# A change to a kernel

A Trainium2 kernel in raw Bass. Each change is traced through the code before it is run; then its result is given, and at the end why.

## The inputs

From the reference program:

~~~python
D_MODEL = 1024
BATCH = 1
SEQ = 1024
DEPTH = 1
CTX_LEN = 256
GRID_W = 64
D_MIX = D_MODEL
D_LRU = D_MIX // 2
LRU_BLOCKS = 8
LRU_BLOCK_W = D_LRU // LRU_BLOCKS
CONV_W = 4
LRU_C = 8.0
GLA_HEADS = 4
D_GLA_V = D_MIX - D_LRU
D_GLA_K = D_GLA_V // 2
GLA_DK = D_GLA_K // GLA_HEADS
GLA_DV = D_GLA_V // GLA_HEADS
GATE_RANK = 16
GATE_TAU = 16.0
GLA_CHUNK = 64
N_EXPERTS = 32
TOP_K = 4
D_EXPERT = D_MODEL
SWIGLU_LIMIT = 7.0
SWIGLU_ALPHA = 1.702
MOE_BLOCK = 128
N_MOD = 6
DEEPNORM_ALPHA = (2.0 * DEPTH) ** 0.25
DEEPNORM_BETA = (8.0 * DEPTH) ** -0.25
LN_EPS = 1e-5
RMS_EPS = 1e-6
SPLIT_SIZES = (D_LRU, D_LRU, D_GLA_K, D_GLA_K, D_GLA_V, D_GLA_V, GATE_RANK)
D_IN = sum(SPLIT_SIZES)
SPLIT_POINTS = tuple(sum(SPLIT_SIZES[:i + 1]) for i in range(len(SPLIT_SIZES) - 1))
kernel_name = "hymba_rglru_gla_moe_dit_layer"
f32 = jnp.float32
~~~

The reference program's inputs, by name, type and shape:

~~~text
x: float32 [1, 1024, 1024]
c: float32 [1, 1024]
ctx: float32 [1, 256, 1024]
c_ctx: float32 [1024]
w_ada: float32 [1, 1024, 6144]
b_ada: float32 [1, 6144]
w_in: float32 [1, 1024, 2576]
conv_w: float32 [1, 4, 512]
conv_b: float32 [1, 512]
lru_wa: float32 [1, 2, 8, 64, 64]
lru_ba: float32 [1, 2, 512]
lru_wx: float32 [1, 2, 8, 64, 64]
lru_bx: float32 [1, 2, 512]
lru_lam: float32 [1, 2, 512]
gla_wa: float32 [1, 2, 16, 256]
gla_ba: float32 [1, 2, 256]
gla_norm_g: float32 [1, 512]
w_out: float32 [1, 1024, 1024]
ln1_g: float32 [1, 1024]
ln1_b: float32 [1, 1024]
w_router: float32 [1, 1024, 32]
b_router: float32 [1, 32]
w_gate: float32 [1, 32, 1024, 1024]
b_gate: float32 [1, 32, 1024]
w_up: float32 [1, 32, 1024, 1024]
b_up: float32 [1, 32, 1024]
w_down: float32 [1, 32, 1024, 1024]
b_down: float32 [1, 32, 1024]
ln2_g: float32 [1, 1024]
ln2_b: float32 [1, 1024]
~~~

## The kernel

This version passes the check below. Parts that the changes do not touch are left out, as marked.

~~~python
import math
from contextlib import ExitStack
import concourse.bass as bass
from concourse import mybir
ALU = mybir.AluOpType
ACT = mybir.ActivationFunctionType
AX_X = mybir.AxisListType.X
F32 = mybir.dt.float32
I32 = mybir.dt.int32
U32 = mybir.dt.uint32
P = 128
BANK = 512
ds = bass.ds
class Chain:
    def __init__(self, eng, sem):
        self.eng, self.sem, self.n = eng, sem, 0
    def link(self, ins):
        self.n += 1
        ins.then_inc(self.sem, 1)
        self.eng.wait_ge(self.sem, self.n)
def layer(nc, x, c, ctx, c_ctx, w_ada, b_ada, w_in, conv_w, conv_b, lru_wa, lru_ba, lru_wx, lru_bx,
          lru_lam, gla_wa, gla_ba, gla_norm_g, w_out, ln1_g, ln1_b, w_router, b_router, w_gate,
          b_gate, w_up, b_up, w_down, b_down, ln2_g, ln2_b, out):
    SEQ, D = x.shape[1], x.shape[2]
# ... lines 25 to 28 left out
    KD = D // P
    NT, NTC = SEQ // P, CTX // P
    D_LRU = conv_w.shape[2]
    JL = D_LRU // P
# ... lines 33 to 38 left out
    NE, TOPK = w_router.shape[2], 4
# ... lines 40 to 42 left out
    HT, QR = 64, 32
    QW = D // 4
# ... lines 45 to 49 left out
    GUP, DNP = 8, 4
    NC = 8
    J_TYP, J_ORD, J_E, J_FIRST, J_LIVE, J_NJ, J_STORED, J_THREE = range(8)
    TROWS = OUTER * INNER + 4
# ... lines 54 to 60 left out
    with ctxs:
        def sb(name, shape, dt=F32):
            return ctxs.enter_context(nc.sbuf_tensor(name, shape, dt))
        def sem(name):
            return ctxs.enter_context(nc.semaphore(name))
        ident = sb("ident", [P, P])
# ... lines 67 to 76 left out
        tab = sb("tab", [1, NC * TROWS], I32)
# ... lines 78 to 81 left out
        def reg(off, *shape):
            n = 1
            for s in shape:
                n *= s
            assert off + n <= AW
            v = arena[:, off:off + n]
            if len(shape) == 2:
                v = v.rearrange("p (a b) -> p a b", a=shape[0])
            if len(shape) == 3:
                v = v.rearrange("p (a b c) -> p a b c", a=shape[0], b=shape[1])
            if len(shape) == 4:
                v = v.rearrange("p (a b c d) -> p a b c d", a=shape[0], b=shape[1], c=shape[2])
            return v
        O_YT, O_XL, O_QT, O_KT, O_V, O_AL, O_U, O_L, O_W, O_Z = (
            0, 8192, 13312, 15360, 17920, 23040, 24320, 34560, 39680, 42752)
        YT = reg(O_YT, KD, SEQ)
        XL = reg(O_XL, JL, L)
# ... lines 99 to 102 left out
        wada1 = [reg(off, 2, 4 * BANK) for off in (0, 4096, O_U, O_U + 4096)]
# ... lines 104 to 106 left out
        arow1 = ada_flat[:, 2048:2048 + BANK]
        prow = reg(O_L, P)
        xin = reg(O_QT, NT + NTC, D)
        uT = reg(O_U, KD, L)
        wv = reg(4096, KD, BANK)
# ... lines 112 to 114 left out
        lH = YT[:, 0:JL]
        gelu_ = reg(O_L + 4096, 2, BANK)
# ... lines 117 to 127 left out
        wout = reg(O_XL, KD, D)
        O_X1 = 24576
        X1 = reg(O_X1, NT, D)
        o = O_X1 + 8192
        xres = reg(o, 2, D); o += 2048
        ybuf = reg(o, 2, D); o += 2048
        h2b = reg(o, 2, D); o += 2048
# ... lines 135 to 140 stand in the diff
        OH = reg(o, NT, TOPK, NE); o += 1024
        Mx = reg(o, NT, NE); o += 256
        Mc = reg(o, NT, NE); o += 256
        lgt = reg(o, NT, NE); o += 256
# ... lines 145 to 148 left out
        iot = reg(o, NE); o += 32
        assert o <= AW
        o = O_X1 + 8192 + 2048
        tmpO = reg(o, NT, TOPK, NE); o += 1024
        Gx = reg(o, NT, NE); o += 256
        rt = reg(o, 16, NE); o += 512
# ... lines 155 to 158 left out
        assert o <= O_X1 + 8192 + 6144
        slot_is = reg(O_X1, NT, TOPK, P)
        job_is = reg(O_X1 + 4096, NT, TOPK, JOBS, 2)
# ... lines 162 to 180 left out
        tabc = small[:, 32:32 + NC].bitcast(I32)
# ... lines 182 to 189 left out
        ring = [reg(2048 * q, 2, D) for q in range(GUP + DNP)]
        o = O_X1 + 8192
        xg = reg(o, D); o += 1024
        xT = reg(o, KD, P); o += 1024
        gb = reg(o, D); o += 1024
        ub = reg(o, D); o += 1024
        sg = reg(o, D); o += 1024
        aT = reg(o, KD, P); o += 1024
        yb = reg(o, D); o += 1024
# ... lines 199 to 205 stand in the diff
        psall = ctxs.enter_context(nc.psum_tensor("psall", [P, 8 * BANK], F32))
        ps = [psall[:, i * BANK:(i + 1) * BANK] for i in range(8)]
        psG, psU = psall[:, 0:2 * BANK], psall[:, 2 * BANK:4 * BANK]
        psT, psY = psall[:, 4 * BANK:6 * BANK], psall[:, 6 * BANK:8 * BANK]
        FULL = [(0, P, 0, 0, D)]
        HALF = [(HT * j, HT * j + HT, 0, BANK * j, BANK) for j in range(2)]
        QUARTER = [(QR * j, QR * j + QR, BANK, QW * j, QW) for j in range(4)]
        JOB_KINDS = {4: (FULL, 0, D), 3: (HALF + QUARTER, 0, BANK + QW), 2: (HALF, 0, BANK), 1: (QUARTER, BANK, BANK + QW)}
        QUARTER_AT = {1: P - QR, 3: HT - QR}
# ... lines 215 to 239 left out
            sem("on_act"), sem("on_dve"), sem("on_turned"), sem("gla_done"))
        d_wout, d_ln1 = sem("d_wout"), sem("d_ln1")
        d_xres = [sem("d_xres0"), sem("d_xres1")]
        out_mm, y_gated, x1_ready, h2_ready, h2_stored, h2_turned, h2T_ready, logit_mm = (
# ... lines 244 to 249 stand in the diff
            sem("iota_ready"), sem("top_exp_in"), sem("top_exp"), sem("tab_stored"), sem("tab_ready"))
        tab_col, moe_clear = sem("tab_col"), sem("moe_clear")
# ... lines 252 to 258 stand in the diff
            sem("g_biased"), sem("sg_ready"), sem("u_clipped"), sem("ug_ready"), sem("act_ready"))
        act_turned, aT_act, aT_dve = sem("act_turned"), sem("aT_act"), sem("aT_dve")
        y_dve, y_stored, yq_stored, yb_free = sem("y_dve"), sem("y_stored"), sem("yq_stored"), sem("yb_free")
# ... lines 262 to 271 left out
        tiles = [("conv", j, j * P, P) for j in range(JL)]
# ... lines 273 to 275 left out
        tiles += [("gate", j, D_LRU + j * P, P) for j in range(JL)]
        tiles += [("g", j, CG + j * P, P) for j in range(HEADS)]
        for n, (kind, j, c0, w) in enumerate(tiles):
            if n == JL:
# ... lines 280 to 290 left out
        for lstep in range(2 * JL):
# ... lines 292 to 316 left out
        def half(ap):
# ... lines 318 to 325 left out
        def settle(eng):
            eng.sem_inc(settled, 1)
# ... lines 328 to 338 left out
        def _(sp):
# ... lines 340 to 355 left out
            for j in range(4):
                sp.dma_start(wada1[j], wada_v[:, 2 * j:2 * j + 2, 0:4 * BANK]).then_inc(d_wada[j], 16)
# ... lines 358 to 375 left out
            for d in range(2):
                for g, w in ((0, lru_wa), (1, lru_wx)):
                    for h in range(2):
                        q = (d * 2 + g) * JL
                        sp.dma_start(lruw[64 * h:64 * h + 64, q:q + JL, 64 * h:64 * h + 64],
# ... lines 381 to 383 left out
            sp.dma_start(ada_flat, b_ada[0:1, 2 * D:6 * D].partition_broadcast(P).rearrange("p a n -> p (a n)")).then_inc(d_bada, 16)
# ... lines 385 to 387 left out
            sp.dma_start(wv, win_v[:, :, CV:CV + BANK]).then_inc(d_wv, 16)
# ... lines 389 to 397 left out
            sp.dma_start(wout, w_out[0].rearrange("(k p) n -> p k n", p=P)).then_inc(d_wout, 16)
# ... lines 399 to 401 left out
            for i, v in enumerate((ln1_g, ln1_b)):
                sp.dma_start(ln1r[:, i], v.partition_broadcast(P).rearrange("p a n -> p (a n)")).then_inc(d_ln1, 16)
            sp.dma_start(wrt, w_router[0].rearrange("(k p) e -> p k e", p=P)).then_inc(d_rt, 16)
            sp.dma_start(brt, b_router.partition_broadcast(P).rearrange("p a n -> p (a n)")).then_inc(d_rt, 16)
            def gu_pieces(e, u):
                for q in range(GUP):
                    if u is not None:
                        sp.wait_ge(gu_used, GUP * u + (q + 1))
                    w_v = (w_gate, w_up)[q % 2][0].rearrange("e (q c p) n -> e q p c n", c=2, p=P)[:, q // 2]
                    sp.dma_start(ring[q], w_v[ds(e, 1)].rearrange("a p c n -> p (a c) n")).then_inc(d_gu[q], 16)
# ... lines 412 to 429 left out
            sp.dma_start(tab[0:1, :], tab_dram[0:TROWS].rearrange("a b -> (a b)").unsqueeze(0)).then_inc(tab_ready, 16)
            sp.wait_ge(tab_ready, 16)
            def dn_pieces(e, u):
                for q in range(DNP):
                    sp.wait_ge(dn_used, DNP * u + (q + 1))
# ... lines 435 to 444 stand in the diff
            bias_rows(0)
            with sp.Fori(0, OUTER) as o4:
                live = sp.value_load(tab[0:1, ds(o4 * (INNER * NC) + J_LIVE, 1)], min_val=0, max_val=1)
                with sp.If(live > 0):
                    with sp.Fori(0, INNER) as i4:
                        u = o4 * INNER + i4
                        nxt = sp.value_load(tab[0:1, ds(u * NC + (2 * NC + J_FIRST), 1)], min_val=0, max_val=1)
                        with sp.If(nxt > 0):
                            e = sp.value_load(tab[0:1, ds(u * NC + (2 * NC + J_E), 1)], min_val=0, max_val=NE - 1)
                            gu_pieces(e, u)
                            sp.wait_ge(gu_free, u + 2)
                            bias_rows(e)
                        now = sp.value_load(tab[0:1, ds(u * NC + (NC + J_FIRST), 1)], min_val=0, max_val=1)
                        with sp.If(now > 0):
                            ed = sp.value_load(tab[0:1, ds(u * NC + (NC + J_E), 1)], min_val=0, max_val=NE - 1)
# ... lines 460 to 462 left out
            njobs = sp.value_load(tab[0:1, J_NJ:J_NJ + 1], min_val=1, max_val=MAXJ)
            sp.wait_ge(dn_used, njobs * DNP + DNP)
            for i, v in enumerate((ln2_g, ln2_b)):
                sp.dma_start(ln2r[:, i], v.partition_broadcast(P).rearrange("p a n -> p (a n)")).then_inc(d_ln2, 16)
# ... lines 467 to 471 left out
                sp.dma_start(out[0, t * P:(t + 1) * P, :], fin[:, t]).then_inc(fin_stored, 16)
            sp.wait_ge(fin_stored, 16 * NT)
        def gate_up(pe, kind, u, order_, k0, k1):
# ... lines 475 to 529 stand in the diff
                    what(4)
                with eng.Else():
                    what(3)
                eng.nop()
            with eng.Else():
                with eng.If(t == 2):
                    what(2)
                with eng.If(t == 1):
                    what(1)
                eng.nop()
        def job_row(eng, regs, row):
            eng.reg_load(regs, tab[0:1, ds(row * NC, len(regs))])
        def typ_of(eng, reg):
            return eng.snap(reg, min_val=0, max_val=4)
        def ord_of(eng, reg, bounded):
            eng.reg_alu(bounded, reg, 16, ALU.max)
            return eng.snap(bounded, min_val=16, max_val=16 * NE)
        def turn(pe, src, n, first=0):
            for k in range(first, n):
                mm = pe.transpose(psT[:, k * P:(k + 1) * P], src[:, k * P:(k + 1) * P], ident[:, :])
            return mm
        @block.tensor
        def _(pe):
            pe.wait_ge(const_ready, 1)
            pe.wait_ge(d_par, 16 * 10)
            pe.transpose(ps[0][:, 0:NPAR], prow[0:NPAR, :], ident[0:NPAR, 0:NPAR]).then_inc(par_turned, 1)
            pe.wait_ge(cs_ready, 1)
            for k in range(KD):
                if k % 2 == 0:
                    pe.wait_ge(d_wada[k // 2], 16)
                for j in range(4):
                    mm = pe.matmul(ps[1][32 * j:32 * j + 2, :], csil[:, k, :], wada1[k // 2][:, k % 2, j * BANK:(j + 1) * BANK],
                                   start=(k == 0), stop=(k == KD - 1), skip_group_check=True)
            mm.then_inc(ada_used, 1)
            def turn_ada():
                pe.wait_ge(arow1_ready, 4)
                for q in range(2 * KD):
                    j, m = q // 4, q % 4
                    r = slice(32 * j, 32 * j + 2)
                    mm = pe.transpose(ps[j][:, 2 * m:2 * m + 2], arow1[r, m * P:(m + 1) * P], ident[r, r])
                mm.then_inc(arow1_out, 1)
            n = 0
            for grp, (t0, t1) in enumerate(((0, 4), (4, 8), (8, 10))):
                pe.wait_ge(d_x[grp], 16)
                for k in range(KD):
# ... lines 575 to 578 left out
                    for i, t in enumerate(range(t0, t1)):
                        mm = pe.transpose(ps[4 + n % 4][:, i * P:(i + 1) * P], xin[:, t, k * P:(k + 1) * P], ident[:, :])
# ... lines 581 to 584 left out
            def decay_logits(pr, d):
# ... lines 586 to 589 left out
                else:
                    pe.wait_ge(adarow_done, NADA)
                    pe.wait_ge(lru_sig, 12 * JL)
# ... lines 593 to 597 left out
            for what, i in plan:
# ... lines 599 to 611 left out
                if what == "ada":
# ... lines 613 to 617 left out
                    pe.wait_ge(lru_sig, min(3 * i + 3, 12 * JL))
# ... lines 619 to 677 left out
            def outputs(pr, T):
# ... lines 679 to 681 left out
                for h in range(2):
                    for d in range(2):
                        pe.matmul(o_at(T, h), gSc[:, T % 2, h, d, :],
                                  V[:, T, (2 * pr + h) * DV:(2 * pr + h + 1) * DV], start=(d == 0), stop=False,
                                  skip_group_check=True)
                for d in range(2):
                    for c, h in ((0, 0), (1, 1), (0, 1), (1, 0)):
                        ch = 2 * T + c
                        mm = pe.matmul(o_at(T, h)[64 * c:64 * c + 64], gQ[pr][64 * h:64 * h + 64, d, ch * CH:(ch + 1) * CH],
                                       gS[64 * h:64 * h + 64, d, slot(order[d].index(ch)), :], start=False,
                                       stop=(d == 1), skip_group_check=True)
# ... lines 693 to 700 left out
            def turn_outputs(pr):
                for T in range(NT):
# ... lines 703 to 705 left out
                    for h in range(2):
                        mm = pe.transpose(o_at(T, h), gN[:, T, h, :], ident[:, :])
# ... lines 708 to 726 left out
            def ranks(T):
                pe.wait_ge(sel_ready, T + 1)
                if T:
                    pe.matmul(ps[7][:, T * NE:(T + 1) * NE], ones[:, :], Mc[:, T - 1, :], start=True, stop=False,
# ... lines 731 to 743 stand in the diff
                        mm = pe.matmul(ps[2 * (t % 2) + s][:, :], YT[:, k, t * P:(t + 1) * P],
                                       wout[:, k, s * BANK:(s + 1) * BANK], start=False, stop=(k == KD - 1))
                    mm.then_inc(out_mm, 1)
            def turn_rows(T):
                pe.wait_ge(h2_ready, T + 1)
                if T >= 1:
                    pe.wait_ge(h2T_ready, 2 * T)
                for k in range(KD):
                    mm = pe.transpose(ps[4 + k // 4][:, (k % 4) * P:(k % 4 + 1) * P],
# ... lines 753 to 776 stand in the diff
                if t < NT:
                    out_gla(t)
# ... lines 779 to 785 stand in the diff
            pe.matmul(ps[7][:, NT * NE:(NT + 1) * NE], ones[:, :], Mc[:, NT - 1, :], start=True, stop=True,
                      skip_group_check=True).then_inc(rank_mm, 1)
            for T in range(NT):
# ... lines 789 to 795 left out
            for parts, h, r in ((HALF, 1, HT), (QUARTER, 2, QUARTER_AT[1]), (QUARTER, 3, QUARTER_AT[3])):
                for p0, p1, _, _, _ in parts:
                    mm = pe.matmul(ps[1][p0:p1, 2 * JOBS * (h - 1):2 * JOBS * h], ident[:, r:r + p1 - p0],
                                   rows2[:, 0, :, :].rearrange("p j a -> p (j a)"), start=True, stop=True,
                                   skip_group_check=True)
# ... lines 801 to 810 left out
            with pe.Fori(0, OUTER) as o4:
                with pe.If(typ_of(pe, typ_p) + typ_of(pe, typ_c) > 0):
                    with pe.Fori(0, INNER) as i4:
# ... lines 814 to 817 left out
                        with pe.If(tp > 0):
# ... lines 819 to 824 left out
                        with pe.If(typ_of(pe, typ_n) > 0):
# ... lines 826 to 834 left out
        def _(act):
# ... lines 836 to 841 left out
            for j in (0, 2):
                act.copy(arow1[32 * j:32 * j + 2, :], ps[1][32 * j:32 * j + 2, :]).then_inc(arow1_ready, 1)
# ... lines 844 to 873 left out
            for what, i in plan:
                if what == "z":
                    if i == 0:
                        act.wait_ge(lru_done, 2 * JL)
# ... lines 878 to 887 left out
                if what in ("gate_r", "gate_i"):
# ... lines 889 to 895 left out
                    for b, (s0, s1) in enumerate(segs_all):
                        act.wait_ge(lru_mm, 3 * (2 * i + g) + b + 1)
                        act.activation((lB, lC)[g][:, s0:s1], ps[JB + b][:, 0:s1 - s0], ACT.Sigmoid,
                                       bias=par[:, (C_BA, C_BX)[g] + d * JL + j:(C_BA, C_BX)[g] + d * JL + j + 1]).then_inc(lru_sig, 1)
                elif what == "decay":
                    j, d = i // 2, i % 2
                    act.wait_ge(lru_sig, 6 * i + 6)
                    act.activation(lA, lB, ACT.Exp, scale=cl[:, d * JL + j:d * JL + j + 1]).then_inc(lru_exp, 1)
                    act.wait_ge(lru_exp, 2 * i + 1)
                    act.activation(lB, lB, ACT.Tanh, scale=ncl[:, d * JL + j:d * JL + j + 1]).then_inc(lru_exp, 1)
# ... lines 906 to 908 left out
                else:
                    kind, j, seg, n = jobs[i]
                    src = ps[i % JB]
                    if kind == "conv":
# ... lines 913 to 916 left out
                        act.activation(to, of, ACT.Identity,
                                       bias=par[:, C_CONVB + j:C_CONVB + j + 1],
                                       scale=par[:, C_CONVW + 2 * JL + j:C_CONVW + 2 * JL + j + 1]).then_inc(conv_started, 1)
                    elif by_act[i]:
                        act.wait_ge(proj_done, i + 1)
                        if kind == "v":
                            act.copy(V[:, j, :], src[:, :]).then_inc(proj_act, 1)
                        elif kind == "gate":
                            ng = 2 * j + seg[0] // BANK
                            act.wait_ge(lru_done, 2 * JL)
# ... lines 927 to 929 left out
                        else:
                            act.activation(grid_half(YT[:, JL + j], seg), half(src), ACT.Silu).then_inc(proj_act, 1)
            def keys_out(pr):
                for g, (bank, group) in enumerate(KEY_GROUPS):
# ... lines 934 to 936 left out
                    for d in sorted({d for d, _ in group}):
                        c = [i for i, (e, _) in enumerate(group) if e == d]
                        t = [group[i][1] for i in c]
                        mm = act.copy(gKT[:, d, t[0]:t[-1] + 1, :],
# ... lines 941 to 985 left out
            for T in range(NT):
# ... lines 987 to 989 left out
                act.activation(xacc[:, T % 2], X1[:, T], ACT.Copy, scale=ALPHA).then_inc(x_scaled, 1)
                if T + 1 < NT:
                    std(T + 1)
# ... lines 993 to 1000 stand in the diff
            act.wait_ge(x_swapped, 1)
            act.copy(xT.rearrange("p k n -> p (k n)"), psT).then_inc(xT_ready, 1)
            act.wait_ge(tab_ready, 16)
# ... lines 1004 to 1007 left out
            with act.Fori(0, OUTER) as o4:
                with act.If(typ_of(act, typ_p) + typ_of(act, typ_c) > 0):
                    with act.Fori(0, INNER) as i4:
                        u = o4 * INNER + i4
                        with act.If(typ_of(act, typ_p) > 0):
                            act.wait_ge(act_turned, u + 1)
                            act.copy(aT[:, 0:4].rearrange("p k n -> p (k n)"), ps[4]).then_inc(aT_act, 1)
                        with act.If(typ_of(act, typ_n) > 0):
                            act.wait_ge(x_swapped, u + 2)
                            act.copy(xT.rearrange("p k n -> p (k n)"), psT).then_inc(xT_ready, 1)
                        with act.Else():
                            act.nop().then_inc(xT_ready, 1)
                        with act.If(typ_of(act, typ_c) > 0):
# ... lines 1021 to 1029 left out
            def row_mean(T):
                act.wait_ge(row_mid, 2 * T - 1)
                act.activation(ln_neg[:, T:T + 1], ln_sum[:, T:T + 1], ACT.Copy, scale=-1.0 / D).then_inc(row_mid, 1)
# ... lines 1033 to 1036 left out
            def row_std(T):
                act.wait_ge(row_sq, T)
                act.activation(ln_std[:, T:T + 1], ln_sq[:, T:T + 1], ACT.Sqrt, scale=1.0 / D, bias=eps_ln[:, :]).then_inc(std_ready, 1)
# ... lines 1040 to 1051 left out
        def _(dve):
# ... lines 1053 to 1127 left out
            for what, i in plan:
# ... lines 1129 to 1147 left out
                if what == "z":
                    if i == 0:
                        dve.wait_ge(lru_done, 2 * JL)
# ... lines 1151 to 1186 left out
                if kind == "gate":
                    dve.wait_ge(proj_act, freed[i][1])
                    yh = grid_half(YT[:, j], seg)
                    dve.tensor_tensor(yh, yh, half(gelu_[:, (2 * j + seg[0] // BANK) % 2]), ALU.mult).then_inc(gated, 1)
# ... lines 1191 to 1225 left out
            dve.wait_ge(gated, 2 * JL)
# ... lines 1227 to 1256 left out
            def gate_outputs(pr):
                for T in range(NT):
                    dve.wait_ge(on_turned, NT * pr + 4 * (T // 4) + 4)
                    for h in range(2):
                        H = 2 * pr + h
                        yv = YT[:, JL + H].rearrange("p (r w) -> p w r", w=GRID_W)[:, 8 * T:8 * T + 8, :]
# ... lines 1263 to 1287 left out
            for T in range(NT):
                dve.tensor_scalar(gN[:, T, 1, :], o_at(T, 1),
                                  rr[:, 2 * T + 1:2 * T + 2], None, ALU.mult).then_inc(on_dve, 1)
# ... lines 1291 to 1296 stand in the diff
                    link(dve.bn_stats(st[:, 6 * s:6 * s + 6], v[:, s * BANK:(s + 1) * BANK]))
                link(dve.bn_aggr(mv, st))
                dve.nop().then_inc(var_ready, 1)
# ... lines 1300 to 1302 left out
            def select(T):
                dve.wait_ge(logit_mm, T + 1)
                dve.tensor_tensor(lgt[:, T], ps[6][:, 0:NE], brt, ALU.add).then_inc(lgt_read, 1)
# ... lines 1306 to 1309 left out
                link(dve.tensor_tensor(OH[:, T], iot.unsqueeze(1).to_broadcast([P, TOPK, NE]),
                                       ixf[:, T, 0:TOPK].unsqueeze(2).to_broadcast([P, TOPK, NE]), ALU.is_equal))
                link(dve.tensor_reduce(Mx[:, T], OH[:, T].rearrange("p k e -> p e k"), AX_X, ALU.add))
# ... lines 1313 to 1317 left out
            for t in range(NT):
# ... lines 1319 to 1329 left out
                for s in range(2):
                    q = slice(s * BANK, (s + 1) * BANK)
# ... lines 1332 to 1407 left out
            link(dve.tensor_reduce(U[:, 1:2], r(T0), AX_X, ALU.add))
            link(dve.tensor_scalar(r(T0), iot, U[:, 1:2], None, ALU.is_equal))
            for i, src in enumerate((JS, PAD, IO, I3)):
                link(dve.tensor_tensor(r(T1), r(T0), r(src), ALU.mult))
                link(dve.tensor_reduce(U[:, 3 + i:4 + i], r(T1), AX_X, ALU.add))
            link(dve.tensor_tensor(U[:, 12:13], uf, U[:, 3:4], ALU.subtract))
            link(dve.tensor_tensor(U[:, 7:8], uf, r(IJ)[:, NE - 1:NE], ALU.is_lt))
# ... lines 1415 to 1420 left out
            link(dve.tensor_scalar(tabc[:, J_E:J_E + 1], U[:, 1:2], float(NE - 1), None, ALU.min))
            link(dve.tensor_scalar(tabc[:, J_ORD:J_ORD + 1], U[:, 5:6], 1.0, 16.0, ALU.max, ALU.mult))
            link(dve.tensor_tensor(tabc[:, J_FIRST:J_FIRST + 1], U[:, 11:12], U[:, 8:9], ALU.mult))
            link(dve.tensor_copy(tabc[:, J_LIVE:J_LIVE + 1], U[:, 7:8]))
            link(dve.tensor_copy(tabc[:, J_NJ:J_NJ + 1], r(IJ)[:, NE - 1:NE]))
# ... lines 1426 to 1434 left out
            for h in range(2):
                q = slice(HT * h, HT * h + HT)
                link(dve.tensor_scalar(ids[q, 1], ids[q, 1], 2.0, float(h), ALU.mult, ALU.add))
            for h in range(4):
                q = slice(QR * h, QR * h + QR)
# ... lines 1440 to 1442 left out
            def weigh(u, kind, order_):
                parts, lo, hi = JOB_KINDS[kind]
                dve.wait_ge(y_dve, u + 1)
                if kind > 1:
                    mm = dve.tensor_copy(wcol, row_w[:, 0 if kind == 4 else 1, ds(u, 1)])
                if kind in (1, 3):
# ... lines 1449 to 1455 stand in the diff
                mm.then_inc(y_biased, 1)
                dve.wait_ge(w_now, u + 1)
                dve.wait_ge(y_biased, u + 2)
# ... lines 1459 to 1461 left out
                                                  in1=adarow[p0:p1, 3, b:b + n], op0=ALU.mult, op1=ALU.mult)
                mm.then_inc(y_dve, 1)
            def swiglu(u, kind):
# ... lines 1465 to 1471 stand in the diff
                for p0, p1, c, b, n in parts:
                    mm = dve.scalar_tensor_tensor(out=ub[p0:p1, c:c + n], in0=psU[p0:p1, c:c + n], scalar=1.0,
                                                  in1=ebias[p0:p1, 1, b:b + n], op0=ALU.add, op1=ALU.add)
                mm.then_inc(gu_free, 1)
                w = slice(lo, hi)
                dve.wait_ge(gu_free, u + 2)
# ... lines 1478 to 1490 left out
            dve.nop().then_inc(y_biased, 2)
            dve.nop().then_inc(w_now, 1)
            dve.nop().then_inc(gu_free, 1)
# ... lines 1494 to 1498 left out
            with dve.Fori(0, OUTER) as o4:
                with dve.If(typ_of(dve, typ_p) + typ_of(dve, typ_c) > 0):
                    with dve.Fori(0, INNER) as i4:
                        u = o4 * INNER + i4
                        tp = typ_of(dve, typ_p)
                        with dve.If(tp > 0):
                            dve.wait_ge(act_turned, u + 1)
                            dve.tensor_copy(aT[:, 4:8].rearrange("p k n -> p (k n)"), ps[5]).then_inc(aT_dve, 1)
                        job_row(dve, [typ_n, ord_n], u + 2)
                        order_ = ord_of(dve, ord_c, wait_c)
                        by_kind(dve, typ_of(dve, typ_c), lambda kind: swiglu(u, kind))
                        with dve.If(tp > 0):
# ... lines 1511 to 1518 left out
            for s in range(2):
                link(dve.bn_stats(st[:, 6 * s:6 * s + 6], fin[:, 0, s * BANK:(s + 1) * BANK]))
# ... lines 1521 to 1533 left out
        def _(pool):
# ... lines 1535 to 1561 left out
            for t in range(NT):
                pool.wait_ge(x1_ready, t + 1)
                if t == 0:
                    pool.iota(tokid, pattern=[[P, NT], [0, TOPK]], base=0, channel_multiplier=1).then_inc(iota_ready, 1)
                    pool.iota(ioti2, pattern=[[1, NE]], base=0, channel_multiplier=0).then_inc(iota_ready, 1)
# ... lines 1567 to 1576 left out
            def gather(col, n):
                pool.tensor_copy(gidx.bitcast(I32), tok_g[:, col]).then_inc(gidx_ready, 1)
                pool.wait_ge(gidx_ready, n)
                settle(pool)
                pool.indirect_dma_start(out=xg, out_offset=None, in_=h2_dram,
                                        in_offset=bass.IndirectOffsetOnAxis(ap=gidx, axis=0)).then_inc(xg_ready, 16)
            def scatter(u, kind):
                if kind > 1:
                    mm = pool.tensor_copy(sidx.bitcast(I32), tok_f[:, 0 if kind == 4 else 1, ds(u, 1)])
                if kind in (1, 3):
                    mm = pool.tensor_copy(sidxq.bitcast(I32), tok_f[:, 2 if kind == 1 else 3, ds(u, 1)])
                mm.then_inc(sidx_ready, 1)
                pool.wait_ge(sidx_ready, u + 1)
                settle(pool)
# ... lines 1591 to 1595 left out
                if kind == 4:
                    add_rows(sidx, slice(0, D), 1).then_inc(y_stored, 16)
                if kind == 3:
                    done = pool.value_load(tab[0:1, ds(u * NC + J_THREE, 1)], min_val=16, max_val=16 * NE)
                    add_rows(sidxq, slice(BANK, BANK + QW), 4).then_inc(yq_stored, 16)
                    pool.wait_ge(yq_stored, done)
                    settle(pool)
                if kind in (2, 3):
                    add_rows(sidx, slice(0, BANK), 2).then_inc(y_stored, 16)
                if kind == 1:
                    add_rows(sidxq, slice(BANK, BANK + QW), 4).then_inc(y_stored, 16)
            pool.wait_ge(moe_clear, 1)
            gather(slice(1, 2), 1)
            pool.wait_ge(moe_clear, 2)
            pool.wait_ge(tab_ready, 16)
            for b in range(2):
                pool.wait_ge(x_stored[b], 8 * NT)
            pool.nop().then_inc(dn_used, DNP)
            pool.nop().then_inc(yb_free, 1)
# ... lines 1615 to 1626 stand in the diff
                    with pool.Fori(0, INNER) as i4:
                        u = o4 * INNER + i4
                        t2 = pool.value_load(tab[0:1, ds(u * NC + (3 * NC + J_TYP), 1)], min_val=0, max_val=4)
                        with pool.If(t2 > 0):
# ... lines 1631 to 1643 stand in the diff
                                stored = pool.value_load(tab[0:1, ds(u * NC + J_STORED, 1)], min_val=16, max_val=16 * P)
                                pool.wait_ge(y_stored, stored)
                                settle(pool)
                            pool.nop().then_inc(yb_free, 1)
                            pool.wait_ge(y_dve, u + 2)
# ... lines 1649 to 1661 stand in the diff
        'lru_lam', 'gla_wa', 'gla_ba', 'gla_norm_g', 'w_out', 'ln1_g', 'ln1_b', 'w_router', 'b_router', 'w_gate',
        'b_gate', 'w_up', 'b_up', 'w_down', 'b_down', 'ln2_g', 'ln2_b']
def kernel(**inputs):
    import numpy as _np
# ... lines 1666 to 1678 left out
~~~

## The check

Each version is built for the chip and then run in the instruction-level simulator with its race detector on. The run must end, and the outputs must be finite and agree with the reference within bounds. A version can fail by a data race, a semaphore race, a deadlock, NaN or inf, wrong values, a read of memory that it has not written, or a refusal by the build. The simulator fills memory that was never written with NaN and refuses most reads of bytes that still belong to an earlier tile.

## Change 1, to the kernel above

~~~diff
--- before.py
+++ after.py
@@ -135,6 +135,7 @@
         h2T = reg(o, KD, P); o += 1024
         ln1r = reg(o, 2, D); o += 2048
         wrt = reg(o, KD, NE); o += 256
+        lgT, esum = reg(o, P), reg(o + P, NE)
         o += 2048
         O_RT = o
         o = O_X1 + 18432
@@ -199,7 +200,6 @@
         ebias = reg(o, 3, D); o += 3072
         assert o <= AW
         xacc = reg(16384, 2, D)
-        brow = reg(O_X1, 3 * D)[0:1, :]
         fin = reg(0, NT, D)
         ln2r = reg(8192, 2, D)
         lnx = reg(10240, 2, D)
@@ -244,6 +244,7 @@
             sem("out_mm"), sem("y_gated"), sem("x1_ready"), sem("h2_ready"), [sem("h2_stored0"), sem("h2_stored1")],
             sem("h2_turned"), sem("h2T_ready"), sem("logit_mm"))
         d_rt, sel_ready, rank_mm, lgt_read = sem("d_rt"), sem("sel_ready"), sem("rank_mm"), sem("lgt_read")
+        part_mm, part_ready = sem("part_mm"), sem("part_ready")
         list_in, list_mm, list_ready, half_mm = sem("list_in"), sem("list_mm"), sem("list_ready"), sem("half_mm")
         x_scaled, x_stored = sem("x_scaled"), [sem("x_stored0"), sem("x_stored1")]
         iota_ready, top_exp_in, top_exp, tab_stored, tab_ready = (
@@ -252,7 +253,7 @@
         y_biased, w_now = sem("y_biased"), sem("w_now")
         d_gu = [sem(f"d_gu{q}") for q in range(GUP)]
         d_dn = [sem(f"d_dn{q}") for q in range(DNP)]
-        d_bias, d_bdn, bias_spread, bdn_spread = sem("d_bias"), sem("d_bdn"), sem("bias_spread"), sem("bdn_spread")
+        d_bias, d_bdn = sem("d_bias"), sem("d_bdn")
         gu_used, dn_used, gu_free = sem("gu_used"), sem("dn_used"), sem("gu_free")
         xg_ready, x_swapped, xT_ready = sem("xg_ready"), sem("x_swapped"), sem("xT_ready")
         g_biased, sg_ready, u_clipped, ug_ready, act_ready = (
@@ -435,10 +436,10 @@
                     w_v = w_down[0].rearrange("e (q c p) n -> e q p c n", c=2, p=P)[:, q]
                     sp.dma_start(ring[GUP + q], w_v[ds(e, 1)].rearrange("a p c n -> p (a c) n")).then_inc(d_dn[q], 16)
                 sp.wait_ge(y_biased, u + 2)
-                sp.dma_start(brow[:, 2 * D:3 * D], b_down[0][ds(e, 1)]).then_inc(d_bdn, 16)
+                sp.dma_start(ebias[:, 2], b_down[0][ds(e, 1)].partition_broadcast(P).rearrange("p a n -> p (a n)")).then_inc(d_bdn, 16)
             def bias_rows(e):
                 for g, b_v in enumerate((b_gate, b_up)):
-                    sp.dma_start(brow[:, g * D:(g + 1) * D], b_v[0][ds(e, 1)]).then_inc(d_bias, 16)
+                    sp.dma_start(ebias[:, g], b_v[0][ds(e, 1)].partition_broadcast(P).rearrange("p a n -> p (a n)")).then_inc(d_bias, 16)
             for b in range(2):
                 sp.wait_ge(x_stored[b], 8 * NT)
             sp.wait_ge(moe_clear, 1)
@@ -475,55 +476,59 @@
             if k0 == 0:
                 pe.wait_ge(xT_ready, u + 1)
                 pe.wait_ge(gu_free, u + 1)
-            for k in range(k0, k1):
-                for g in range(2):
-                    q = 2 * (k // 2) + g
-                    if k % 2 == 0:
-                        pe.wait_ge(d_gu[q], order_)
-                        if kind < 4:
-                            settle(pe)
-                    w = ring[q][:, k % 2]
-                    if kind == 4:
-                        for s in range(2):
-                            mm = pe.matmul(ps[2 * g + s], xT[:, k, :], w[:, s * BANK:(s + 1) * BANK],
-                                           start=(k == 0), stop=(k == KD - 1))
-                    if kind in (2, 3):
-                        for j in range(2):
-                            mm = pe.matmul(ps[2 * g][HT * j:HT * j + HT, :], xT[:, k, HT:P], w[:, j * BANK:(j + 1) * BANK],
-                                           start=(k == 0), stop=(k == KD - 1), skip_group_check=True)
-                    if kind in (1, 3):
-                        r = slice(QUARTER_AT[kind], QUARTER_AT[kind] + QR)
-                        for j in range(4):
-                            mm = pe.matmul(ps[2 * g + 1][QR * j:QR * j + QR, 0:QW], xT[:, k, r], w[:, j * QW:(j + 1) * QW],
-                                           start=(k == 0), stop=(k == KD - 1), skip_group_check=True)
-                    if k % 2:
-                        mm.then_inc(gu_used, 1)
+            sweeps = {4: ("full",), 3: ("half", "quarter"), 2: ("half",), 1: ("quarter",)}[kind]
+            for sweep in sweeps:
+                for k in range(k0, k1):
+                    for g in range(2):
+                        q = 2 * (k // 2) + g
+                        if k % 2 == 0 and sweep == sweeps[0]:
+                            pe.wait_ge(d_gu[q], order_)
+                            if kind < 4:
+                                settle(pe)
+                        w = ring[q][:, k % 2]
+                        if sweep == "full":
+                            for s in range(2):
+                                mm = pe.matmul(ps[2 * g + s], xT[:, k, :], w[:, s * BANK:(s + 1) * BANK],
+                                               start=(k == 0), stop=(k == KD - 1))
+                        if sweep == "half":
+                            for j in range(2):
+                                mm = pe.matmul(ps[2 * g][HT * j:HT * j + HT, :], xT[:, k, HT:P], w[:, j * BANK:(j + 1) * BANK],
+                                               start=(k == 0), stop=(k == KD - 1), skip_group_check=True)
+                        if sweep == "quarter":
+                            r = slice(QUARTER_AT[kind], QUARTER_AT[kind] + QR)
+                            for j in range(4):
+                                mm = pe.matmul(ps[2 * g + 1][QR * j:QR * j + QR, 0:QW], xT[:, k, r], w[:, j * QW:(j + 1) * QW],
+                                               start=(k == 0), stop=(k == KD - 1), skip_group_check=True)
+                        if k % 2 and sweep == sweeps[-1]:
+                            mm.then_inc(gu_used, 1)
         def down(pe, kind, u, order_):
             pe.wait_ge(aT_act, u + 1)
             pe.wait_ge(aT_dve, u + 1)
             pe.wait_ge(y_biased, u + 1)
-            for k in range(KD):
-                if k % 2 == 0:
-                    pe.wait_ge(d_dn[k // 2], order_)
-                    if kind < 4:
-                        settle(pe)
-                w = ring[GUP + k // 2][:, k % 2]
-                if kind == 4:
-                    for s in range(2):
-                        mm = pe.matmul(ps[6 + s], aT[:, k, :], w[:, s * BANK:(s + 1) * BANK],
-                                       start=(k == 0), stop=(k == KD - 1))
-                if kind in (2, 3):
-                    for j in range(2):
-                        mm = pe.matmul(ps[6][HT * j:HT * j + HT, :], aT[:, k % 4, HT * (k // 4):HT * (k // 4) + HT],
-                                       w[:, j * BANK:(j + 1) * BANK],
-                                       start=(k == 0), stop=(k == KD - 1), skip_group_check=True)
-                if kind in (1, 3):
-                    for j in range(4):
-                        mm = pe.matmul(ps[7][QR * j:QR * j + QR, 0:QW], aT[:, 4 + k % 2, QR * (k // 2):QR * (k // 2) + QR],
-                                       w[:, j * QW:(j + 1) * QW],
-                                       start=(k == 0), stop=(k == KD - 1), skip_group_check=True)
-                if k % 2:
-                    mm.then_inc(dn_used, 1)
+            sweeps = {4: ("full",), 3: ("half", "quarter"), 2: ("half",), 1: ("quarter",)}[kind]
+            for sweep in sweeps:
+                for k in range(KD):
+                    if k % 2 == 0 and sweep == sweeps[0]:
+                        pe.wait_ge(d_dn[k // 2], order_)
+                        if kind < 4:
+                            settle(pe)
+                    w = ring[GUP + k // 2][:, k % 2]
+                    if sweep == "full":
+                        for s in range(2):
+                            mm = pe.matmul(ps[6 + s], aT[:, k, :], w[:, s * BANK:(s + 1) * BANK],
+                                           start=(k == 0), stop=(k == KD - 1))
+                    if sweep == "half":
+                        for j in range(2):
+                            mm = pe.matmul(ps[6][HT * j:HT * j + HT, :], aT[:, k % 4, HT * (k // 4):HT * (k // 4) + HT],
+                                           w[:, j * BANK:(j + 1) * BANK],
+                                           start=(k == 0), stop=(k == KD - 1), skip_group_check=True)
+                    if sweep == "quarter":
+                        for j in range(4):
+                            mm = pe.matmul(ps[7][QR * j:QR * j + QR, 0:QW], aT[:, 4 + k % 2, QR * (k // 2):QR * (k // 2) + QR],
+                                           w[:, j * QW:(j + 1) * QW],
+                                           start=(k == 0), stop=(k == KD - 1), skip_group_check=True)
+                    if k % 2 and sweep == sweeps[-1]:
+                        mm.then_inc(dn_used, 1)
         def by_kind(eng, t, what):
             with eng.If(t > 2):
                 with eng.If(t > 3):
@@ -731,13 +736,12 @@
                               skip_group_check=True)
                 pe.matmul(ps[7][:, T * NE:(T + 1) * NE], tri[:, :], Mx[:, T, :], start=(T == 0), stop=True,
                           skip_group_check=True).then_inc(rank_mm, 1)
-            def out_lru(t):
-                if t >= 2:
+            def out_lru(t, half_):
+                if t >= 2 and half_ == 0:
                     pe.wait_ge(y_gated, 2 * (t - 1))
-                for s in range(2):
-                    for k in range(JL):
-                        pe.matmul(ps[2 * (t % 2) + s][:, :], YT[:, k, t * P:(t + 1) * P],
-                                  wout[:, k, s * BANK:(s + 1) * BANK], start=(k == 0), stop=False)
+                for k in range(JL):
+                    pe.matmul(ps[2 * (t % 2) + half_][:, :], YT[:, k, t * P:(t + 1) * P],
+                              wout[:, k, half_ * BANK:(half_ + 1) * BANK], start=(k == 0), stop=False)
             def out_gla(t):
                 for s in range(2):
                     for k in range(JL, KD):
@@ -753,24 +757,31 @@
                                       h2b[:, T % 2, k * P:(k + 1) * P], ident[:, :])
                     if k % 4 == 3:
                         mm.then_inc(h2_turned, 1)
-            def logits(T):
+            def logit_parts(T):
                 if T == 0:
                     pe.wait_ge(d_rt, 32)
                 pe.wait_ge(h2T_ready, 2 * T + 2)
+                for b in range(2):
+                    for j in range(4):
+                        k = 4 * b + j
+                        mm = pe.matmul(ps[6][NE * j:NE * j + NE, P:2 * P], wrt[:, k, :], h2T[:, k, :],
+                                       start=(b == 0), stop=(b == 1), skip_group_check=True)
+                mm.then_inc(part_mm, 1)
+            def logits(T):
+                pe.wait_ge(part_ready, T + 1)
                 if T >= 1:
                     pe.wait_ge(lgt_read, T)
-                for k in range(KD):
-                    mm = pe.matmul(ps[6][:, 0:NE], h2T[:, k, :], wrt[:, k, :],
-                                   start=(k == 0), stop=(k == KD - 1))
-                mm.then_inc(logit_mm, 1)
+                pe.matmul(ps[6][:, 0:NE], lgT, esum, start=True, stop=True, skip_group_check=True).then_inc(logit_mm, 1)
                 if T >= 1:
                     ranks(T - 1)
             pe.wait_ge(sc_ready, 4 * NT)
             pe.wait_ge(gated, 2 * JL)
             pe.wait_ge(d_wout, 16)
-            out_lru(0)
+            for half_ in range(2):
+                out_lru(0, half_)
             turn_outputs(1)
-            out_lru(1)
+            for half_ in range(2):
+                out_lru(1, half_)
             pe.wait_ge(gla_done, 32)
             pe.wait_ge(gla_done, 4)
             for t in range(NT + 1):
@@ -779,7 +790,11 @@
                 if t >= 1:
                     turn_rows(t - 1)
                 if t + 2 < NT:
-                    out_lru(t + 2)
+                    out_lru(t + 2, 0)
+                if t >= 1:
+                    logit_parts(t - 1)
+                if t + 2 < NT:
+                    out_lru(t + 2, 1)
                 if t >= 1:
                     logits(t - 1)
             ranks(NT - 1)
@@ -993,8 +1008,12 @@
                 for b in range(2):
                     act.wait_ge(h2_turned, 2 * T + b + 1)
                     if b == 0 and T:
-                        act.wait_ge(logit_mm, T)
+                        act.wait_ge(part_mm, T)
                     act.copy(h2T[:, 4 * b:4 * b + 4, :], ps[4 + b][:, :].rearrange("p (a b) -> p a b", b=P)).then_inc(h2T_ready, 1)
+                act.wait_ge(part_mm, T + 1)
+                if T:
+                    act.wait_ge(logit_mm, T)
+                act.copy(lgT, ps[6][:, P:2 * P]).then_inc(part_ready, 1)
             act.wait_ge(top_exp_in, 1)
             act.activation(ev, ev, ACT.Exp).then_inc(top_exp, 1)
             act.nop().then_inc(aT_act, 1)
@@ -1291,6 +1310,7 @@
             gate_outputs(1)
             dve.wait_ge(gla_done, 32)
             dve.wait_ge(adarow_done, NADA + 1)
+            link(dve.tensor_reduce(esum, ident[:, :].rearrange("p (j e) -> p e j", j=4), AX_X, ALU.add))
             nstat = [0]
             def stats(v):
                 for s in range(2):
@@ -1449,7 +1469,7 @@
                     mm = dve.tensor_copy(wcolq, row_w[:, 2 if kind == 1 else 3, ds(u, 1)])
                 mm.then_inc(w_now, 1)
                 dve.wait_ge(dn_used, u * DNP + DNP)
-                dve.wait_ge(bdn_spread, order_)
+                dve.wait_ge(d_bdn, order_)
                 dve.wait_ge(yb_free, u + 1)
                 for p0, p1, c, b, n in parts:
                     mm = dve.tensor_tensor(yb[p0:p1, c:c + n], psY[p0:p1, c:c + n], ebias[p0:p1, 2, b:b + n], ALU.add)
@@ -1465,7 +1485,7 @@
                 parts, lo, hi = JOB_KINDS[kind]
                 s7 = 1.0 / (1.0 + math.exp(-SWIGLU * LIMIT))
                 dve.wait_ge(gu_used, u * GUP + GUP)
-                dve.wait_ge(bias_spread, order_)
+                dve.wait_ge(d_bias, order_ * 2)
                 for p0, p1, c, b, n in parts:
                     mm = dve.tensor_tensor(gb[p0:p1, c:c + n], psG[p0:p1, c:c + n], ebias[p0:p1, 0, b:b + n], ALU.add)
                 mm.then_inc(g_biased, 1)
@@ -1615,12 +1635,6 @@
             pool.nop().then_inc(sidx_ready, 1)
             pool.wait_ge(x_swapped, 1)
             gather(slice(2, 3), 2)
-            def spread_rows():
-                pool.partition_broadcast(ebias[:, 0:2].rearrange("p a n -> p (a n)"), brow[:, 0:2 * D]).then_inc(bias_spread, 16)
-            def spread_down():
-                pool.partition_broadcast(ebias[:, 2], brow[:, 2 * D:3 * D]).then_inc(bdn_spread, 16)
-            pool.wait_ge(d_bias, 32)
-            spread_rows()
             with pool.Fori(0, OUTER) as o4:
                 live = pool.value_load(tab[0:1, ds(o4 * (INNER * NC) + J_LIVE, 1)], min_val=0, max_val=1)
                 with pool.If(live > 0):
@@ -1631,13 +1645,6 @@
                             pool.wait_ge(x_swapped, u + 2)
                             settle(pool)
                             gather(ds(u + 3, 1), u + 3)
-                        nxt = pool.value_load(tab[0:1, ds(u * NC + (2 * NC + J_FIRST), 1)], min_val=0, max_val=1)
-                        with pool.If(nxt > 0):
-                            ordn = pool.value_load(tab[0:1, ds(u * NC + (2 * NC + J_ORD), 1)], min_val=16, max_val=16 * NE)
-                            pool.wait_ge(gu_free, u + 2)
-                            pool.wait_ge(d_bias, ordn * 2)
-                            settle(pool)
-                            spread_rows()
                         tp = pool.value_load(tab[0:1, ds(u * NC + J_TYP, 1)], min_val=0, max_val=4)
                         with pool.If(tp > 0):
                             with pool.If(u > 1):
@@ -1649,13 +1656,6 @@
                             settle(pool)
                             by_kind(pool, tp, lambda kind: scatter(u, kind))
                             pool.nop()
-                        now = pool.value_load(tab[0:1, ds(u * NC + (NC + J_FIRST), 1)], min_val=0, max_val=1)
-                        with pool.If(now > 0):
-                            ordc = pool.value_load(tab[0:1, ds(u * NC + (NC + J_ORD), 1)], min_val=16, max_val=16 * NE)
-                            pool.wait_ge(y_biased, u + 2)
-                            pool.wait_ge(d_bdn, ordc)
-                            settle(pool)
-                            spread_down()
                         pool.nop()
                     pool.nop()
 _INS = ['x', 'c', 'ctx', 'c_ctx', 'w_ada', 'b_ada', 'w_in', 'conv_w', 'conv_b', 'lru_wa', 'lru_ba', 'lru_wx', 'lru_bx',
~~~

### Trace

1. The hunks, in order.
 - Two names are added in the gap after `wrt`: `lgT` (128 columns) and `esum` (32).
 - `brow` is removed.
 - Semaphores `part_mm` and `part_ready` are added; `bias_spread` and `bdn_spread` go.
 - SP sends bias rows straight into `ebias` with a broadcast source.
 - `gate_up` and `down` run kind 3 as a half sweep, then a quarter sweep.
 - `out_lru` is split by bank half.
 - `logit_parts` writes four quadrants of `ps[6][:, P:2 * P]`; `logits` becomes one matmul of `lgT` with `esum`.
 - The PE loop order changes to match.
 - ACT copies bank 6 to `lgT`.
 - DVE builds `esum`.
 - `weigh` and `swiglu` wait on `d_bdn` and `d_bias`.
 - Pool loses its spreads and their waits.

2. Space. `o = O_X1 + 8192` is 32768. Then `xres` ends at 34816, `ybuf` at 36864, `h2b` at 38912, `h2T` at 39936, `ln1r` at 41984 and `wrt` at 42240. `lgT` is 42240..42368 and `esum` 42368..42400. `OH` starts at `O_X1 + 18432` = 43008. The new names stay below it, and `o` still grows by 2048. The printed layout has no live overlap. Older data in the W area (39680..42752) is followed by DVE's `wait_ge(gla_done, 32)` before `esum` is written; the exact old tenants are left out.

3. `esum` values. `ident` viewed as "p e j" and summed over j gives `esum[p, e] = 1` where p % 32 == e. Part j holds contributions of k = j and k = 4 + j in partitions 32j..32j+31, with tokens along the columns. `lgT.T @ esum` therefore sums four parts, so all eight k enter once, giving [tokens, NE]. The `link` completes the write before DVE goes on to the statistics from which h2 and the logits follow.

4. Accumulation in bank 6. For b = 0 each quadrant starts its own group; for b = 1 it adds. Is a group cleared by another's start? The Trainium skill's PSUM page limits the clear to the bank times the quadrants written, so j = 1 leaves j = 0 alone. `logits` starts over the whole bank only after `part_ready`, when the parts are complete and read. All 128 partitions by 128 columns are written before ACT copies them.

5. Handshake for T = 0, 1, 7. `part_mm` reaches T+1, ACT copies, `part_ready` reaches T+1, and PE runs `logits(T)`. At T = 0 no older wait applies. At T = 1 ACT waits `part_mm >= 1` before overwriting `h2T` and `logit_mm >= 1` before overwriting `lgT`; both cover PE's reads of tile 0. At T = 7, the waits are `part_mm` 7, 8 and `logit_mm` 7, all produced earlier in PE order. PE's intervening `out_lru(t + 2, 1)` has no wait. No cycle is formed.

6. Does `logit_parts(T)` write bank 6 while DVE still reads `ps[6][:, 0:NE]` for T-1? The `lgt_read` wait stands only in `logits(T)`. ACT's copy also waits for `logit_mm` T, not for `lgt_read`. By bytes the columns are disjoint, but the skill's PSUM page says that two engines collide on one bank and quadrant, reads included. An indirect order is possible: `logit_parts(T)` needs `h2T_ready` 2T+2, and ACT runs `std(T + 1)` before those copies; DVE produces the statistics. If `select(T - 1)` precedes those statistics or the x1 of tile T on DVE, the read is ordered. DVE's loop body at 1319 to 1407 is left out, so this remains open and is the main doubt.

7. `out_lru(t, half_)`. Banks are 2*(t%2)+half_, as before; half 0 waits for `y_gated` 2*(t-1), and half 1 follows in PE order. `out_gla` continues both groups with start=False. Bank 6 traffic in between touches neither. Closed.

8. Sweeps. For kind 3, half uses `ps[2 * g]`, quarter `ps[2 * g + 1]`, on disjoint banks, each with its own k == 0 start. Waits on `d_gu` occur on the first sweep, and increments on the last: eight over all k, in the same q order. Could SP depend on an increment delayed to sweep two? The first expert's pieces wait for no `gu_used` (`if u is not None`), and a later expert's were released by the `gu_used` of the job before its first, so PE never waits for its own later increment. A half-sweep read precedes the quarter's increment, and matmuls complete in order. `down` gives four increments likewise. Single-sweep kinds behave as before.

9. Bias DMAs. `b_v[0][ds(e, 1)].partition_broadcast(P)` has [P, 1, D], flattened to [P, D], matching `ebias[:, g]`. Counts: `bias_rows` adds 32 per expert, `order_` is 16 times the ordinal, so `order_ * 2` is 32 for the first and 64 for the second. Can later DMAs meet an earlier wait? The next `bias_rows` follows `sp.wait_ge(gu_free, u + 2)`, after swiglu(u) read both rows. `d_bdn` adds 16 against `order_`.

10. Overwriting `ebias[:, 2]`. DVE starts `y_biased` at 2. At u = 0 SP's wait for 2 passes and the first row is loaded; at u = 1 SP waits for 3, given by weigh(1) after its read. A middle trip u = 5 waits for 7, from weigh(5). The removed pool wait was this same count, and SP holds it already.

11. First load of `ebias` (39936..43008) over `ln1r`, `wrt`, `lgT` and `esum`. SP has passed `tab_ready`, `x_stored` and `moe_clear` 1. The last `logits` is read by DVE before the table is built, so PE's reads precede. Pool formerly also passed `moe_clear` 2; what DVE does between 1 and 2 is partly left out, though its printed scratch (`rt`, `tmpO`) ends below 38912 and `OH` starts at 43008.

12. Removed pool blocks. They carried `d_bias`, `d_bdn`, `gu_free` and `y_biased` waits; none guarded the scatter or gather, which keep `x_swapped` and `y_dve`. No printed wait on either spread semaphore remains.

13. Weighing. No step shows a certain fault. The riskiest access is the bank 6 write of `logit_parts(T)` beside DVE's read of T-1; nothing printed closes it directly, only the possible chain through `std(T + 1)` and h2. `pe.wait_ge(part_ready, T + 1)` closes its ACT counterpart. The forecast is a pass, with a bank conflict as the chief alternative.

Verdict before the run: it passes the check (chance of passing: 60 in 100).

### Result

The version failed with a data race.

~~~text
PsumBankConflict: PSUM bank conflict (core 0): PE WRITE(psall) and the earlier DVE READ(psall) both use PSUM bank 6, partitions 0-31, and nothing orders them: the earlier instruction is DVE instruction #614 and engine PE is only synchronized with DVE instructions through #613.
Prior Instruction I-4954 : DVE TensorTensor wait:S[logit_mm]>=7 out=[dt.float32@arena_set+44736:[[45056, 128], [1, 32]]] in=[dt.float32@psall_set+3072:[[4096, 128], [1, 32]], dt.float32@lruw_set+640:[[2048, 128], [1, 32]]] op=AluOpType.add  update:S[lgt_read]++1
Current Instruction I-2198 :  PE Matmult wait:S[h2T_ready]>=16 out=[dt.float32@psall_set+3200:[[4096, 32], [1, 128]]] in=[dt.float32@arena_set+38912:[[45056, 128], [1, 128]], dt.float32@arena_set+41984:[[45056, 128], [1, 32]]] start_tensor_calc=True stop_tensor_calc=False tile_size=(128, 32) tile_position=(0, 0) 
~~~

## Trying a fix

Step 6 found it. At T = 7 (`h2T_ready` 16), `logit_parts` writes bank 6 while `select(6)`, DVE #614 (`logit_mm` 7), is unordered; PE knows only #613. Its `lgt_read` wait stands later, in `logits`. It must precede the part matmuls and still covers `logits`.

~~~diff
--- before.py
+++ after.py
@@ -762,4 +762,6 @@
                     pe.wait_ge(d_rt, 32)
                 pe.wait_ge(h2T_ready, 2 * T + 2)
+                if T >= 1:
+                    pe.wait_ge(lgt_read, T)
                 for b in range(2):
                     for j in range(4):
@@ -770,6 +772,4 @@
             def logits(T):
                 pe.wait_ge(part_ready, T + 1)
-                if T >= 1:
-                    pe.wait_ge(lgt_read, T)
                 pe.matmul(ps[6][:, 0:NE], lgT, esum, start=True, stop=True, skip_group_check=True).then_inc(logit_mm, 1)
                 if T >= 1:
~~~

`lgt_read` 7 completes `select(6)` before PE writes any part of tile 7, and ACT's later bank 6 read inherits that order through `part_mm`. `select(T - 1)` needs `logit_mm` T, which PE issued earlier. The new risk is a cycle through ACT, now held at `part_mm`; likely none, since the earlier tiles raised no conflict and tile 7 is ACT's last. A hidden fault in the bias loads or the job loop weighs more. Chance of passing: 83 in 100.

The patched version passed the check.

The pass confirms that `lgt_read` ahead of the part matmuls removes the conflict and that no cycle forms; it was not run on a chip. This cures the fault. It gives up only letting the part matmuls run before DVE's read of the previous tile's logits, and keeps every part of the change. ACT's copy from bank 6 is now ordered behind that read as well, through `part_mm`. The forecast's reason that the earlier tiles raised no conflict says nothing about a cycle. Whether one forms depends partly on DVE's loop, which is left out; the pass settles it for the simulator.

## Why change 1 failed

The rule goes by bank and 32-partition quadrant, not by address, reads included: it stands on the skill's PSUM page. Before the change, `logits` waited on `lgt_read` before its first write to the bank, and that protected DVE's read. The page reports `PSUM_COLLISION`, status 1004 and wrong read data when such accesses overlap, so a chip would be exposed; not run.

The trace in hindsight. Step 6 went wrong. It found the pair and the missing wait, then kept it open on "ACT runs `std(T + 1)` before those copies". It never took the last trip: the printed `if T + 1 < NT:` gives no `std(8)` at T = 7. That earlier trips are ordered through it is likely, not shown. By the message the rest of that chain does not reach `select(6)` either: once PE has issued the `logits(6)` that `select(6)` waits for, the printed waits up to the write of `logit_parts(7)` are `sel_ready` 6, `h2_ready` 8 and `h2T_ready` 14 and 16, with none on `lgt_read` 7.

Step 13 made this doubt a pass, although step 6 states the decisive collision rule. Its sentence that `pe.wait_ge(part_ready, T + 1)` closes "its ACT counterpart" holds for PE's writes beside ACT's read, and goes no further. That wait orders PE behind ACT; it does not order ACT's read of bank 6 against DVE's read. In the failing version both wait on `logit_mm` T, so this second pair, which step 6 had also named, had no printed wait of its own; the patched version orders it through `part_mm`.

Step 1 lists the new order without noting that a write to bank 6 now comes ahead of the wait on `lgt_read`.

To carry over. When a change adds an earlier write to a PSUM bank and quadrant that another engine still reads, check that a wait, direct or through a chain that holds, orders the first new write there behind that read, whatever the columns. Test any indirect chain on the last trip, where `T + 1 < NT` guards drop links.
